# A change to a kernel

A Trainium2 kernel in raw Bass. Each change is traced through the code before it is run; then its result is given, and at the end why.

## The inputs

From the reference program:

~~~python
D_MODEL = 1024
BATCH = 1
SEQ = 512
DEPTH = 1
A_HEADS = 4
A_HEAD_DIM = 128
IDX_HEADS = 8
IDX_DIM = 64
TOPK_MAX = 256
B_HEADS = 4
B_KEY_DIM = 128
B_VAL_DIM = 128
B_CHUNK = 64
C_HEADS = 4
C_Q_RANK = 384
C_KV_RANK = 256
C_NOPE = 128
C_ROPE = 64
C_V = 128
ROPE_THETA = 10000.0
REL_BUCKETS = 32
REL_MAX_DIST = 128
D_FF = -(-8 * D_MODEL // (3 * 256)) * 256
QBLOCK = 128
EPS = 1e-6
N_BRANCH = 3
NEG_BIG = -1e30
LB_FLOOR = 1e-30
A_WIDTH = A_HEADS * A_HEAD_DIM
B_WIDTH = B_HEADS * B_VAL_DIM
C_WIDTH = C_HEADS * C_V
IN_SPLITS = (A_HEADS * A_HEAD_DIM, A_HEAD_DIM, A_HEAD_DIM,
             IDX_HEADS * IDX_DIM, IDX_DIM, IDX_HEADS,
             B_HEADS * B_KEY_DIM, B_HEADS * B_KEY_DIM,
             B_HEADS * B_VAL_DIM, B_HEADS * B_VAL_DIM,
             C_Q_RANK, C_KV_RANK, C_ROPE,
             N_BRANCH * D_MODEL)
IN_COLS = sum(IN_SPLITS)
ATTN_WIDTH = 512
N_HEADS = 8
HEAD_DIM = 64
N_KV_GROUPS = 2
HEADS_PER_GROUP = N_HEADS // N_KV_GROUPS
def setup_inputs(seed=0):
    out = dict(first_inputs(seed))
    for name, value in second_inputs(seed + 1).items():
        if name != "x":
            out[name + "_2"] = value
    return out
def setup_inputs(seed=0):
    import zlib
    import numpy as np
    out = dict(_drawn_inputs(seed))
    spreads = {}
    factors = {'mla_q_norm': 8.0,
     'mla_kv_norm': 8.0,
     'hgrn_out_norm': 8.0,
     'attn_norm': 4.16,
     'ffn_norm': 5.251,
     'final_norm': 2.828,
     'b_ada_2': 8.0,
     'norm_g_2': 8.0,
     'q_norm_g_2': 8.0,
     'k_cmp_norm_g_2': 8.0,
     'k_slc_norm_g_2': 8.0,
     'k_win_norm_g_2': 8.0,
     'cmp_pos_k_2': 8.0,
     'cmp_pos_v_2': 8.0,
     'cmp_w1_k_2': 5.345,
     'cmp_w2_k_2': 5.165,
     'ssm_a_re_2': 64.0,
     'ssm_a_im_2': 64.0,
     'ssm_log_dt_2': 64.0,
     'ssm_b_re_2': 64.0,
     'ssm_b_im_2': 64.0,
     'ssm_c_re_2': 64.0,
     'ssm_c_im_2': 64.0,
     'glu_w_2': 3.237,
     'glu_b_2': 180.244}
    for name, (base, spread) in spreads.items():
        noise = np.random.default_rng([zlib.crc32(name.encode()), seed]).standard_normal(out[name].shape)
        drawn = base * np.exp(spread * noise) if base else spread * noise
        out[name] = __import__('jax').numpy.asarray(drawn.astype(out[name].dtype))
    for name, factor in factors.items():
        out[name] = (out[name] * factor).astype(out[name].dtype)
    return out
~~~

## The kernel

This version passes the check below. Parts that the changes do not touch are left out, as marked.

~~~python
import itertools
import math
import numpy as np
from concourse import mybir
F32 = mybir.dt.float32
I32 = mybir.dt.int32
BF16 = mybir.dt.bfloat16
F32R = mybir.dt.float32r
ALU = mybir.AluOpType
ACT = mybir.ActivationFunctionType
AX = mybir.AxisListType
P = 128
# ... lines 13 to 15 left out
KD = D // P
# ... lines 17 to 19 left out
CHUNK = 2048
SLOTS = 4
PIECE = 1024
PIECES = 4
# ... lines 24 to 26 left out
NCMP = (T - 32) // 16 + 1
# ... lines 28 to 109 left out
assert sum(k for _, k in PLACES) == len(BESIDE)
# ... lines 111 to 118 left out
    return sum(k for _, k in PLACES[:i])
def width(parts):
# ... lines 121 to 126 left out
    beside = {f"rows1_{n}": [tile, tile] for n in ("bi0", "bi1")}
# ... lines 128 to 132 left out
    for i, (n, _) in enumerate(BESIDE):
# ... lines 134 to 158 left out
    at = {n: i for i, (n, _) in enumerate(plan())}
# ... lines 160 to 238 left out
SMALL = {"g_attn": 8, "g_ffn": 8, "g_final": 8, "g_cq": 3, "g_ckv": 2, "g_ob": 1, "g_2": 8, "b_ada": 24, "c2": 8,
         "glu_b": 4, "ssm_d": 16, "rel": 16, "rel_before": 16, "rel_last": 16, "g_q": 64, "g_kc": 64, "g_ks": 64, "g_kw": 64, "pos_k": 32, "w2_k": 128,
         "pos_v": 32, "w2_v": 128, "a_re": 16, "a_im": 16, "log_dt": 16}
CONST = {"ident": P, "ones": P, "misc": 4, "causal": P, "level": (LEVELS + 1) * P, "reset": T, "time": STEPS_N, "same": 32, "invf": 32,
         "cos2": P, "sin2": P, "cmp_neg": NT * CSLOT, "cmp_ok": NT * CSLOT, "least": 1}
def offsets(sizes):
    at, out = 0, {}
# ... lines 246 to 251 left out
        self.count, self.known, self.named = {}, known, {}
# ... lines 253 to 258 left out
    def at(self, name):
        return self.known[name] if self.known is not None else 1
def two_blocks_kernel(nc, wstream, ssm, xT, consts, small, pos_row, pos_col, pos_key, gated, outT, known):
    tally = Tally(known)
    up, at = tally.up, tally.at
# ... lines 264 to 270 left out
    heads = sb("heads", PIECES * PIECE)
# ... lines 272 to 274 left out
    rows = sb("rows", 24 * P)
# ... lines 276 to 281 left out
    chosen = sb("chosen", NT * (NT + 1) // 2 * P, BF16)
# ... lines 283 to 285 left out
    stat = sb("stat", 512)
# ... lines 287 to 289 left out
    ring_r, h_r, wide_r = rounded("ring", SLOTS * CHUNK), rounded("h_sb", KD * T), rounded("wide", 5760)
    heads_r, x_r = rounded("heads", PIECES * PIECE), rounded("x_sb", KD * T)
    work_r, tiles_r = rounded("work", 4608), rounded("tiles", 22 * T)
    X = x_sb[:, :].rearrange("p (k t) -> p k t", k=KD)
    H = h_sb[:, :].rearrange("p (k t) -> p k t", k=KD)
    TL = tiles[:, :].rearrange("p (k t) -> p k t", k=22)
    ROW = rows[:, 0:NT * 712].rearrange("p (n c) -> p n c", n=NT)
    coff, _ = offsets(CONST)
    soff, _ = offsets(SMALL)
# ... lines 299 to 306 left out
    score = nc.alloc_psum_tensor("score", [P, 4 * T], F32)
    sums_ = nc.alloc_psum_tensor("sum", [P, 2 * T], F32)
    U = [nc.alloc_psum_tensor(f"turn{i}", [P, T], F32) for i in range(2)]
    S = [score[:, z * T:(z + 1) * T] for z in range(2)]
    G = [sums_[:, T:2 * T], score[:, 2 * T:3 * T], score[:, 3 * T:4 * T]]
    O = [sums_[:, 0:T]]
    PAIR = [score[:, 0:2 * T], score[:, 2 * T:4 * T]]
    OUT = [sums_[:, 0:T], sums_[:, T:2 * T]]
    def part(t, a, n, **shape):
        v = t[:, a:a + n]
        return v.rearrange("p (k t) -> p k t", **shape) if shape else v
# ... lines 318 to 336 left out
    EIGHTHS = [(key, o) for key in range(NT) for o in range(8)]
    BIAS_BANKS = [[S[0], S[1]], [U[0], U[1]]]
# ... lines 339 to 354 left out
    def upto(n):
        return n * (n + 1) // 2 * P
    H_HEAD = part(wide_r, 0, KD * T, k=KD)
    H_REST = h_r[:, :].rearrange("p (k t) -> p k t", k=KD)
# ... lines 359 to 362 left out
    XG_HEAD = [part(probs_r, z * T, T) for z in range(4)] + [part(wide_r, (8 + z) * T, T) for z in range(2)]
# ... lines 364 to 382 left out
    KT2 = part(rows, 0, 4 * T, k=4)
# ... lines 384 to 389 left out
    KC2, KCB, VB = part(rows, 2688, 256, k=2), part(rows, 2944, 128, k=2), TL[:, 0, :]
# ... lines 391 to 415 left out
    WIDE_HEAD = H_REST
    WIDE_REST = [TL_REST[:, 6 + k if k < 4 else k - 2, :] for k in range(KD)]
# ... lines 418 to 432 left out
    CK = [v.rearrange("p (j a c) -> p j a c", j=16, a=STEP + 1) for v in (part(rows, 0, 2560), part(heads, 0, 2560))]
# ... lines 434 to 441 left out
    SC = {n: stat[:, 240 + 16 * i:256 + 16 * i] for i, n in enumerate(
# ... lines 443 to 447 left out
    gain_in, first_in, const_in, small_in, pos_in, x_in = sem("gain_in"), sem("first_in"), sem("const_in"), sem("small_in"), sem("pos_in"), [sem(f"x{i}_in") for i in range(4)]
    slot_in = [sem(f"slot{i}_in") for i in range(SLOTS)]
    gemm_full, gemm_done = sem("gemm_full"), sem("gemm_done")
    score_full, score_done = sem("score_full"), sem("score_done")
    turn_full, turn_done = sem("turn_full"), sem("turn_done")
    sum_full, sum_done = sem("sum_full"), sem("sum_done")
# ... lines 454 to 457 left out
    act_step, dve_step, pool_step = sem("act_step"), sem("dve_step"), sem("pool_step")
# ... lines 459 to 463 left out
    pieces, piece_of = [], {}
    for n_, parts_ in plan():
# ... lines 466 to 471 left out
    def chunk(name, t=ring):
        i = chunk_at[name]
        return t[:, (i % SLOTS) * CHUNK:(i % SLOTS) * CHUNK + chunks[i][1]]
    WOUT2 = piece_of["wout2_0"][0][0]
    def head_piece(p):
        return heads_r[:, p % PIECES * PIECE:p % PIECES * PIECE + pieces[p][2]]
# ... lines 478 to 498 left out
    with block:
        @block.sync
        def _(sp):
            sp.dma_start(sml[:, 0:KD], small[:, 0:KD]).then_inc(gain_in, 16)
            sp.dma_start(x_sb[:, 0:2 * T], xT[:, 0:2 * T]).then_inc(x_in[0], 16)
            for i, (name, cols) in enumerate(chunks):
# ... lines 505 to 515 left out
                if name == "rows2_s":
                    sp.wait_ge(gemm_full, at("full sums final 1"))
# ... lines 518 to 531 left out
                if name == "rows2_w":
                    sp.wait_ge(gemm_done, at("have u"))
# ... lines 534 to 547 left out
            for j in range(4, KD):
                sp.wait_ge(turn_done, at(f"added out {j}"))
# ... lines 550 to 552 left out
        def _(pe):
            seen, sums = set(), [0]
# ... lines 555 to 560 left out
            def gemm_bank():
                n = tally.count.get("gemm_full", 0)
                if n >= 3:
                    pe.wait_ge(gemm_done, n - 2)
# ... lines 565 to 571 left out
            def turn_bank():
                n = tally.count.get("turn_full", 0)
                if n >= 2:
# ... lines 575 to 577 left out
                    else:
                        pe.wait_ge(turn_done, n - 1 - others)
                return U[n % 2]
            def sum_bank():
                n = sums[0]
                sums[0] += 1
                if n >= 1:
                    pe.wait_ge(sum_done, n)
                return O[0]
            def product(out, pairs, ready=None):
                for i, (l, r) in enumerate(pairs):
                    if ready:
                        pe.wait_ge(ready[0], at(ready[1][i]))
                    mm = pe.matmul(out, l, r, start=(i == 0), stop=(i == len(pairs) - 1))
                return mm
            split_seen = set()
            def triple(out, name, c, n, ah, ar, start, stop, last=False, moving=False):
                p, c0, _ = [v for v in piece_of[name] if v[1] <= c][-1]
                if p not in split_seen:
                    split_seen.add(p)
                    pe.wait_ge(dve_step, at(f"split {p}"))
# ... lines 599 to 607 left out
            def split_tile(out, name, c, acts, ready=None, halves=False):
                n = len(acts)
                for k, (ah, ar) in enumerate(acts):
                    if ready:
                        pe.wait_ge(dve_step, at(ready[k]))
# ... lines 613 to 646 left out
            def run(units, n=None):
                for _ in (units if n is None else itertools.islice(units, n)):
                    pass
# ... lines 650 to 675 left out
            def square_sums(name, sums, ready, tiles_=range(NT)):
                b = gemm_bank()
                pe.wait_ge(dve_step, at(ready))
                for z, src in enumerate(sums):
                    for i, n in enumerate(tiles_):
# ... lines 681 to 683 left out
                up(gemm_full, f"full sums {name}")
            def spread(name, i=0, s=slice(0, T)):
                b = turn_bank()
# ... lines 687 to 694 stand in the diff
                        if k == KD - 1:
                            yield mm
            def turn(name, blocks, ready):
                b = turn_bank()
                pe.wait_ge(*ready)
                for src, r, dst in blocks:
# ... lines 701 to 707 stand in the diff
                    if i < last:
                        n, h = items[i]
                        cols = (n + 1) * P
                        b = score_bank()
                        pairs = [(q[:, n * P:(n + 1) * P], k[:, 0:cols]) for q, k in zip(query(h), key(h))]
                        for j, (l, r) in enumerate(pairs):
                            mm = pe.matmul(b[:, 0:cols], l, r, start=(j == 0), stop=False)
                        if masked is None:
                            mm = pe.matmul(b[:, n * P:cols], ident_b[:, :], causal_b[:, :], start=False, stop=True)
                        else:
                            mm = pe.matmul(b[:, 0:cols], ident_b[:, :], masked(n), start=False, stop=True)
                        mm.then_inc(score_full, 1)
                        up(score_full, f"full {name} score {i}")
                    if 1 <= i <= last:
                        n, h = items[i - 1]
                        b = turn_bank()
                        pe.wait_ge(score_done, at(f"{name} probs {i - 1}"))
                        for j in range(n + 1):
                            mm = pe.transpose(b[:, j * P:(j + 1) * P],
                                              probs[:, (i - 1) % 2 * T + j * P:(i - 1) % 2 * T + (j + 1) * P], ident)
                        mm.then_inc(turn_full, 1)
# ... lines 729 to 739 stand in the diff
                        up(sum_full, f"{name} summed {i - 2}")
                    if beside is not None:
                        beside(i)
                    if i >= 3 and items[i - 3][1] == heads - 1:
                        n = items[i - 3][0]
                        turn(f"{name} o {n}", [(work[:, j * P:(j + 1) * P], P, j * P) for j in range(4)],
                             (sum_done, at(f"{name} o {n}")))
            def rows_out(name, cols, acts, w, kt, used):
                for n in range(NT):
                    b = gemm_bank()
                    product(b[:, 0:cols], [(acts(k)[:, n * P:(n + 1) * P], w(k)) for k in range(kt)]).then_inc(gemm_full, 1)
# ... lines 751 to 758 stand in the diff
            pe.wait_ge(first_in, 16)
            square_sums("attn", [H[:, 0, :]], "summed attn")
            units = split_units("proj1", PROJ1, raw, first=1, last=2)
            run(units, 2)
            spread("attn")
            run(units)
            run(split_rows("rows1_av", 200, raw))
            run(split_units("proj1", PROJ1, acts1, first=2, ready=[f"split attn {k}" for k in range(KD)]))
            pe.wait_ge(const_in, 16)
            units = split_units("proj1b", PROJ1B, acts1)
            pe.wait_ge(gemm_done, at("tile ik 0"))
            pe.wait_ge(turn_done, tally.count["turn_full"])
# ... lines 771 to 782 left out
            units = itertools.chain(*[split_rows(f"rows1_bi{z}", 256, acts1) for z in range(2)], split_units("proj1g", PROJ1G, acts1),
# ... lines 784 to 790 left out
            for h in range(4):
                q, k = TL[:, 9 + h, :], TL[:, h, :]
                pe.wait_ge(gemm_done, at("tile bq 3"))
                pe.wait_ge(act_step, at("keys rec"))
                def blocks(name, pairs, ready):
                    b = turn_bank()
                    if ready is not None:
                        pe.wait_ge(dve_step, at(ready))
                    for j, (l, r) in enumerate(pairs):
                        mm = pe.matmul(b[:, j * P:(j + 1) * P], l, r, start=True, stop=True)
                    mm.then_inc(turn_full, 1)
                    up(turn_full, name)
# ... lines 803 to 814 left out
                pe.wait_ge(turn_done, at(f"rec weights {h}"))
                pe.wait_ge(gemm_done, at("have bi"))
# ... lines 817 to 826 left out
            pe.wait_ge(turn_done, at("ckvT"))
# ... lines 828 to 850 left out
            pe.wait_ge(turn_done, at("qpeT"))
            pe.wait_ge(gemm_done, at("have vc"))
# ... lines 853 to 858 left out
            for i, (key, o) in enumerate(EIGHTHS):
                if i == 0:
                    pe.wait_ge(score_done, tally.count["score_full"])
                elif i == 1:
                    pe.wait_ge(turn_done, tally.count["turn_full"])
                else:
                    pe.wait_ge(bias_done, i - 1)
                for g in range(4 * o, 4 * o + 4):
                    by = STEP_OF[g % 4]
                    pe.wait_ge(*{"act": (act_step, at(f"signs {i} {g}") if by == "act" else 0), "dve": (dve_step, at(f"steps {i}")),
# ... lines 869 to 875 left out
                        mm = pe.matmul(dst[:, :, g % 4 * 16:g % 4 * 16 + 16], l, REL[by == "act"].rearrange("p (z c) -> p z c", z=3),
                                       start=True, stop=True)
                    mm.then_inc({"act": signs_used, "dve": steps_used, "pool": pool_used}[by], 1)
# ... lines 879 to 886 stand in the diff
                b = turn_bank()
                first = branch[2 - b_]
                split_product(b[:, :], f"up_{u // 4}", u % 4 * 4 * P, [(OUT_HEAD[first + k], TL_REST[:, first + k, :]) for k in range(4)],
                              None if j else [f"split out {first + k}" for k in range(4)]).then_inc(turn_full, 1)
                up(turn_full)
                if u % 4 == 3:
                    tally.named[f"used up_{u // 4}"] = tally.count["turn_full"]
            acts = [(XG_HEAD[k], H_REST[:, k, :]) for k in range(KD)]
            mixed = [(H_HEAD[:, k, :], TL_REST[:, MIX[k], :]) for k in range(KD)]
            for j in range(8):
                b = turn_bank()
                split_product(b[:, :], f"wout_{j // 2}", j % 2 * KD * P, mixed,
                              None if j else [f"split mixed {k}" for k in range(KD)]).then_inc(turn_full, 1)
# ... lines 900 to 902 left out
            outs = [gemm_bank(), turn_bank()]
# ... lines 904 to 909 left out
            pe.wait_ge(dve_step, at("summed ffn"))
# ... lines 911 to 914 left out
            for j in range(1, NFF):
                b = gemm_bank()
                split_product(b[:, :], f"ff_{j}", 0, acts).then_inc(gemm_full, 1)
# ... lines 918 to 924 left out
                split_product(b[:, :], f"ff_{j}", KD * P, acts).then_inc(turn_full, 1)
# ... lines 926 to 928 left out
            def split_down(out, j, z):
                for k in range(11):
                    i = 11 * z + k
                    if j == 0:
                        pe.wait_ge(dve_step, at(f"split hidden {i}"))
# ... lines 934 to 955 left out
            pe.wait_ge(dve_step, at("ada summed"))
# ... lines 957 to 970 left out
            def u_half(j, hf):
                b = gemm_bank()
                w = have(f"proj2_{j // 2}").rearrange("p (c k n) -> p c k n", c=2, k=KD)
                product(b[:, HALVES[hf]], [(w[:, j % 2, k, :], H[:, k, HALVES[hf]]) for k in range(KD)],
                        None if j else (act_step, [f"normed block2 {k} {hf}" for k in range(KD)])).then_inc(gemm_full, 1)
# ... lines 976 to 979 left out
            units = itertools.chain(*[row_units(f"rows2_{n}", width(parts), H) for n, parts in ROWS2], first)
# ... lines 981 to 1022 left out
            for b4 in range(5):
                if b4 < 4:
                    for z in range(2):
                        b = turn_bank()
                        pe.wait_ge(gemm_done, at(f"in weights {z} {b4}"))
# ... lines 1028 to 1037 left out
                if b4 >= 1:
                    i = b4 - 1
                    b = O[0]
                    pe.wait_ge(*((y_done, i) if i else (sum_done, sums[0])))
# ... lines 1042 to 1052 left out
            def compress(kv):
                b = gemm_bank()
                pe.wait_ge(dve_step, at(f"blocks {kv}"))
                for i in range(2):
                    w = have(f"cmp_{kv}{i}").rearrange("p (l n) -> p l n", n=256)
                    for l in range(8):
                        mm = pe.matmul(b[0:2 * NCMP, 0:256], CB[kv][:, 8 * i + l, :], w[:, l, :], start=(i + l == 0), stop=(8 * i + l == 15))
                    mm.then_inc(gemm_full if i else cmp_used, 1)
                    up(gemm_full if i else cmp_used, f"used cmp_{kv}{i}")
                    yield
# ... lines 1063 to 1075 stand in the diff
                b = gemm_bank()
                product(b[:, :], [(w[:, k, j * P:(j + 1) * P], Y_BY_STEP[k]) for k in range(4)]).then_inc(gemm_full, 1)
                up(gemm_full)
                if j == 1:
# ... lines 1080 to 1084 left out
            compressing = compress("v")
# ... lines 1086 to 1090 left out
            def hidden_out(kv):
                b = turn_bank()
                pe.wait_ge(turn_done, at(f"hidden T {kv}"))
# ... lines 1094 to 1101 left out
            def compressed_scores():
                pe.wait_ge(turn_done, at("kcT"))
# ... lines 1104 to 1117 left out
            def compressed_sums(n):
                b = turn_bank()
                pe.wait_ge(turn_done, at(f"cmp probsT {n // 2}"))
# ... lines 1121 to 1125 left out
            def pair_scores(p):
                a_, n, hs = ROUNDS[p]
                cols = (n + 1) * P
                if p == 0:
                    pe.wait_ge(turn_done, at("qrT 3"))
                elif p == 1:
                    pe.wait_ge(gemm_done, at("hidden v"))
                elif p == CMP_AT + 1:
                    pe.wait_ge(dve_step, at("cmp masked"))
# ... lines 1135 to 1158 left out
            def pair_sums(p, q, first):
# ... lines 1160 to 1162 left out
                if h % 4 == 0:
                    if i < 8:
                        pe.wait_ge(*((y_done, 4) if i == 0 else (gemm_done, at("hidden v"))))
                    else:
                        pe.wait_ge(sum_done, at(f"pair o {i - 5}"))
                pe.wait_ge(turn_act if p in BY_ACT and first else turn_done, at(f"pair probsT {p} {first}"))
# ... lines 1169 to 1175 left out
            def wide_half(e, first):
                for k in range(4, KD) if first else range(4):
                    if first and e == 0:
                        pe.wait_ge(dve_step, at(f"split ssm {k - 4}"))
# ... lines 1180 to 1183 left out
            for p in range(len(ROUNDS) + 2):
                if p == CMP_AT:
                    compressed_scores()
                if p < len(ROUNDS):
                    pair_scores(p)
                if p >= 2:
# ... lines 1190 to 1203 stand in the diff
                    compressed_sums(CMP_SUMS.index(p))
                if p in ATT_TURNS:
                    turn_attention(ATT_TURNS.index(p))
# ... lines 1207 to 1215 left out
            for n in range(NT):
                pe.wait_ge(dve_step, at(f"split late {n}"))
# ... lines 1218 to 1220 left out
            acts = [(WIDE_HEAD[:, k, :], WIDE_REST[k]) for k in range(KD)]
            for j in range(4, 8):
                split_product(turn_bank()[:, :], f"wout2_{j // 2}", j % 2 * KD * P, acts).then_inc(turn_full, 1)
                up(turn_full)
        @block.scalar
        def _(act):
            def step(ins, name=None, sem_=act_step):
                n = up(sem_, name)
                ins.then_inc(sem_, 1)
                act.wait_ge(sem_, n)
# ... lines 1231 to 1237 left out
            def attention_exp(name, heads, logits=None, beside=None):
                for i in range(NT * heads):
# ... lines 1240 to 1242 left out
                    if i >= 2:
                        act.wait_ge(turn_full, at(f"full {name} turn {i - 2}"))
                    if h == 0 and n >= 2:
                        act.wait_ge(sum_done, at(f"{name} o {n - 2}"))
# ... lines 1247 to 1264 left out
            def head(name, dst, src):
                step(act.activation(dst, src, ACT.Identity), f"head {name}")
            def square(name, dst, src, scale=1.0):
                step(act.activation(dst, src, ACT.Square, scale=scale), f"squared {name}")
            def sums_out(name, n=NT):
                step(act.activation(SC["c"][:, 0:1], con("misc")[:, 1:2], ACT.Sqrt))
                k = drained[0]
                drained[0] += 1
                act.wait_ge(gemm_full, k + 1)
# ... lines 1274 to 1279 stand in the diff
                    act.wait_ge(x_in[k // 2], 16)
# ... lines 1281 to 1286 stand in the diff
            act.wait_ge(small_in, 16)
            dest = {"iq": 0, "ik": 4, "bf": 5, "bq": 9, "aq": 13, "ak": 17, "bg": 18}
            scales = {"bq": P ** -0.5, "aq": P ** -0.5, "bg": 0.5}
# ... lines 1290 to 1293 left out
            units = project(PROJ1)
# ... lines 1295 to 1299 left out
            for k in range(KD):
                act.wait_ge(dve_step, at(f"normed attn {k}"))
# ... lines 1302 to 1305 left out
            act.wait_ge(dve_step, at("rstd attn"))
            for n in range(NT):
                drain(ROW[:, n, 0:200], "have av" if n == NT - 1 else None, scale=ROOT[:, n:n + 1], cols=200)
# ... lines 1309 to 1312 left out
            units = project(PROJ1B)
# ... lines 1314 to 1340 left out
            def drains1():
                for z in range(2):
                    for n in range(NT):
                        drain(ROW[:, n, 200 + 256 * z:456 + 256 * z], "have bi" if (z, n) == (1, NT - 1) else None, cols=256)
# ... lines 1345 to 1376 left out
            units, ended = drains1(), [0]
            def drains(upto):
# ... lines 1379 to 1448 left out
            def signs(i):
                key, o = EIGHTHS[i]
# ... lines 1451 to 1591 left out
            units = drains2()
# ... lines 1593 to 1626 left out
            def hidden(kv):
                drain(HROW(kv)[0:2 * NCMP, :], f"hidden {kv}", func=ACT.Gelu_apprx_tanh, cols=256, rows_=2 * NCMP)
            hidden("k")
            for j in range(4):
                drain(H[:, 4 + j, :], f"glu {j}", func=ACT.Tanh, scale=0.5, bias=GLUB[:, j:j + 1])
# ... lines 1632 to 1637 left out
            def attention_head(n):
                act.wait_ge(dve_step, at(f"attn T {n}"))
                head(f"attn T {n}", WIDE_HEAD[:, 0:4, n * P:(n + 1) * P], TL[:, 6:10, n * P:(n + 1) * P])
            def second_turned(p):
                act.wait_ge(turn_full, at(f"full pair turn {p} 1"))
                if p >= 2:
                    act.wait_ge(sum_full, at(f"pair summed {ENDS[p - 2]}"))
                step(act.activation(PROBT(p, 1), U[(at(f"full pair turn {p} 1") - 1) % 2][:, 0:(ROUNDS[p][1] + 1) * P], ACT.Identity),
                     f"pair probsT {p} 1", turn_act)
            for p, (a_, n, hs) in enumerate(ROUNDS):
                act.wait_ge(dve_step, at(f"pair max {p}"))
                if p >= 2:
                    act.wait_ge(turn_full, at(f"full pair turn {p - 2} {bank_turns(p - 2)[-1][0]}"))
                for q, h in enumerate(hs):
                    i, c = item(p, q), 8 + p % 2 * 4 + q
                    if h % 4 == 0 and i >= 16:
                        act.wait_ge(sum_done, at(f"pair o {i - 13}"))
# ... lines 1655 to 1666 left out
                if p in WOUT2_HEADS:
                    if p == WOUT2_HEADS[0]:
                        act.wait_ge(turn_done, at("cmp added 3"))
# ... lines 1670 to 1676 left out
        def _(dve):
            def step(ins, name=None, sem_=dve_step):
                n = up(sem_, name)
                ins.then_inc(sem_, 1)
                dve.wait_ge(sem_, n)
            turned = [0]
            def split(name, x, head, rest):
                dve.wait_ge(act_step, at(f"head {name}"))
                tt(rest, x, head.bitcast(F32), ALU.subtract, f"split {name}")
            rested = [0]
            def weight_rests(n=1, upto=None):
                for p in range(rested[0], rested[0] + n if upto is None else upto):
                    name, c, cols = pieces[p]
                    dve.wait_ge(act_step, at(f"head {p}"))
# ... lines 1691 to 1715 left out
            def rms_scale(name, gain, heads, before=None):
                dve.wait_ge(act_step, at(f"root {name}"))
                dve.wait_ge(gemm_done, at(f"mean {name}"))
# ... lines 1719 to 1728 left out
            def add_squares(name, k, acc, x, last):
                dve.wait_ge(act_step, at(f"squared {name} {k}"))
                tt(acc, acc, x, ALU.add, last)
            def take_turn(name, dst, scalar=None, cols=T, rows_=P, view=None, eng=None):
                n = turned[0]
                turned[0] += 1
                dve.wait_ge(turn_full, n + 1)
                src = U[n % 2][0:rows_, 0:cols]
                if view is not None:
                    src = view(src)
                if scalar is None:
                    ins = dve.tensor_copy(dst, src)
                else:
                    ins = dve.tensor_scalar(dst, src, scalar, None, ALU.mult)
                step(ins, name, turn_done)
            def attention_max(name, heads, finish, take_o=None, biased=None, beside=None):
                items = [(n, h) for n in range(NT) for h in range(heads)]
                last = len(items)
                for i in range(last + 3):
# ... lines 1748 to 1761 left out
                    if 1 <= i <= last:
                        n, h = items[i - 1]
                        if i - 1 >= 2:
                            dve.wait_ge(sum_full, at(f"{name} summed {i - 3}"))
# ... lines 1766 to 1780 left out
            def sum_out(fill, write):
                dve.wait_ge(sum_full, at(fill))
                write(O[0])
            def probs_over_sums(name, dst, heads):
                def finish(n):
                    last = (n + 1) * heads - 1
                    dve.wait_ge(score_done, at(f"{name} probs {last}"))
                    r = stat[:, 16 + (n % 2) * 8:16 + (n % 2) * 8 + heads]
# ... lines 1789 to 1795 stand in the diff
                    step(dve.tensor_tensor(dst(n).rearrange("p (h d) -> p h d", h=heads), o3, rb, ALU.mult),
                         f"{name} o {n}", sum_done)
                return finish
            def o_to_tiles(name, first):
                def take(n):
# ... lines 1801 to 1815 stand in the diff
            rms_scale("attn", lambda k: sm("g_attn")[:, k:k + 1], X_HEAD, before=lambda: weight_rests(2))
            weight_rests(2)
            dve.wait_ge(gemm_done, at("have av"))
            tt(ROW[:, :, 128:136], ROW[:, :, 128:136], ROOT.unsqueeze(2).broadcast_to([P, NT, 8]), ALU.mult)
# ... lines 1820 to 1848 left out
            for i in range(TOPK // 8):
# ... lines 1850 to 1852 left out
                if i == 4:
                    dve.wait_ge(act_step, at("rec ln"))
# ... lines 1855 to 1858 left out
            dve.wait_ge(act_step, at("rec floor"))
# ... lines 1860 to 1867 left out
            dve.wait_ge(gemm_done, at("tile bq 3"))
            dve.wait_ge(act_step, at("keys rec"))
# ... lines 1870 to 1875 left out
            def rec_cross(h):
                dve.wait_ge(act_step, at(f"rec ends {h}"))
# ... lines 1878 to 1883 left out
            def rec_mean(h):
                r = stat[:, 32 + h:48:4]
                dve.wait_ge(act_step, at(f"squared rec {h}"))
# ... lines 1887 to 1895 left out
            for h in range(4):
# ... lines 1897 to 1920 left out
                for l in range(LEVELS):
# ... lines 1922 to 1924 left out
                    dve.wait_ge(act_step, at(f"rec e {h} {l}"))
# ... lines 1926 to 1933 left out
                    if h == 1 and l < 4:
                        dve.wait_ge(gemm_done, at(f"tanh bg {l}"))
# ... lines 1936 to 1938 left out
                    if (h, l) == (2, 5):
                        dve.wait_ge(act_step, at("squared latents"))
# ... lines 1941 to 1976 left out
            dve.wait_ge(act_step, at("trig"))
# ... lines 1978 to 2028 left out
            def steps(i):
                key, o = EIGHTHS[i]
# ... lines 2031 to 2036 left out
            for i, (key, o) in enumerate(EIGHTHS):
# ... lines 2038 to 2041 left out
                for n in range(key, NT, 2):
                    lo, count = upto(n) + key * P + 16 * o, min(2, NT - n)
                    parts_ = BIAS_BANKS[i % 2][(n - key) // 2].rearrange("p (e c) -> p e c", e=2)[:, 0:count, 0:192]
                    parts_ = parts_.rearrange("p e (z t h) -> p e h t z", z=3, h=4)
# ... lines 2046 to 2060 left out
            attention_max("dsa", 4, probs_over_sums("dsa", lambda n: work[:, 0:T], 4), o_to_tiles("dsa", 13), biased, beside=beside_dsa)
# ... lines 2062 to 2203 left out
            def fold_out_weights():
                t1, t2, c0, c1 = cols32("t1"), cols32("t2"), CK[0][:, :, 0, :], CK[1][:, :, 0, :]
# ... lines 2206 to 2225 left out
            def squares_final(k):
                if k == 1:
                    dve.wait_ge(act_step, at("squared block2 0"))
# ... lines 2229 to 2242 left out
            def last_summed(hf):
                s = HALVES[hf]
                for z, name in enumerate(("final", "block2")):
                    dve.wait_ge(act_step, at(f"squared {name} 7 {hf}"))
                    tt(SQ[z][:, s], SQ[z][:, s], SQ[4 + z][:, s], ALU.add, f"summed final 7 {hf}" if z else None)
            def half_rstd(hf):
                s = slice(2 * hf, 2 * hf + 2)
                mean, mean2, root, root2 = MEANS[:, 0, s], MEANS[:, 1, s], ROOT[:, s], ROOT2[:, s]
                dve.wait_ge(act_step, at(f"root final {hf}"))
                dve.wait_ge(gemm_done, at(f"mean final {hf}"))
# ... lines 2253 to 2257 left out
                dve.wait_ge(act_step, at(f"root block2 {hf}"))
# ... lines 2259 to 2310 left out
            for b in range(4):
                s_, c_, t1, wr, wi = SSM("sin", b), SSM("cos", b), SSM("t1"), SSM("wr"), SSM("wi")
                sr, si = SSM("sr", b), SSM("si", b)
                dve.wait_ge(act_step, at(f"waves {b}"))
# ... lines 2315 to 2338 left out
            dve.wait_ge(gemm_done, at("have rows2"))
# ... lines 2340 to 2366 left out
            def blocks(kv, tile):
                pos = sm(f"pos_{kv}")
                dve.wait_ge(swapped[kv], 32)
                for e, g, hf in itertools.product(range(2), range(2), range(2)):
                    r = slice(64 * e, 64 * e + 64)
                    src = (TL[r, tile, :] if e == g else SWAPPED[kv][r, :]).rearrange("p (n l) -> p l n", l=16)
                    tt(CB[kv][r, 8 * hf:8 * hf + 8, g * NCMP:(g + 1) * NCMP], src[:, e:16:2, hf:hf + NCMP],
                       pos[r, 16 * hf + e:16 * hf + 16:2].unsqueeze(2).broadcast_to([64, 8, NCMP]), ALU.add,
                       f"blocks {kv}" if e and g and hf else None)
            dve.wait_ge(gemm_done, at("have vcr 0"))
# ... lines 2377 to 2391 stand in the diff
                step(dve.tensor_copy(GB[z], R2[:, :, 1024 + z:1048:3]), "branch logits" if z == 2 else None)
            take_turn("hidden T k", HIDK[:, :, 0:2 * NCMP], cols=P, view=lambda v: v.rearrange("p (k t) -> p k t", k=2)[:, :, 0:2 * NCMP])
            for j in range(4):
                if j % 2 == 0:
# ... lines 2396 to 2401 stand in the diff
                stt(TL[:, 2 + j, :].rearrange("p (m a) -> p a m", a=STEP), H[:, 4 + j, :].rearrange("p (a m) -> p a m", a=STEP), 1.0,
                    TL[:, 10 + j, :].rearrange("p (a m) -> p a m", a=STEP), ALU.add, ALU.mult, "ssm out" if j == 3 else None)
                if j == 2:
# ... lines 2405 to 2410 stand in the diff
            cn = con("cmp_neg").rearrange("p (n t) -> p n t", n=NT)
            ck = con("cmp_ok").rearrange("p (n t) -> p n t", n=NT)
            s4 = CMP_P.rearrange("p (n h t) -> p n h t", n=NT, h=8)
            s3 = CMP_P.rearrange("p (k t) -> p k t", t=CSLOT)
            m32, r32 = stat[:, 256:288], stat[:, 288:320]
            def compressed(p):
# ... lines 2417 to 2432 left out
                if p == 2:
# ... lines 2434 to 2436 left out
                    for z in range(4):
                        r = slice(32 * z, 32 * z + 32)
                        step(dve.tensor_copy(VB[r, :].rearrange("p (g d) -> p g d", g=2)[:, :, 64 * z:64 * z + 64],
                                             U[m % 2][r, 0:P].rearrange("p (g d) -> p g d", g=2)),
                             None, turn_done if z == 3 else dve_step)
                    dve.wait_ge(pool_step, at("rstd kc"))
                    tt(kr, kr, stat[0:NCMP, 32:34].unsqueeze(2).broadcast_to([NCMP, 2, 64]), ALU.mult)
# ... lines 2444 to 2457 stand in the diff
                    m = CMP_TURNS.index(p)
                    take_turn(f"cmp probsT {m}", CMP_T[:, m * T:(m + 1) * T])
                if p in CMP_SUMS:
                    m, n = turned[0], CMP_SUMS.index(p)
                    turned[0] += 1
                    dve.wait_ge(turn_full, m + 1)
                    step(dve.tensor_tensor(ATT[:, n, :], U[m % 2][:, :], ATT[:, n, :], ALU.add), f"cmp added {n}", turn_done)
            def pair_finish(i):
# ... lines 2466 to 2471 left out
                dve.wait_ge(sum_full, at(f"pair summed {i}"))
# ... lines 2473 to 2479 left out
            def attention_rest(n):
                cols = slice(n * P, (n + 1) * P)
                dve.wait_ge(act_step, at(f"head attn T {n}"))
                tt(tiles_r[:, 6 * T:10 * T].rearrange("p (k t) -> p k t", k=4)[:, :, cols], TL[:, 6:10, cols],
                   WIDE_HEAD[:, 0:4, cols].bitcast(F32), ALU.subtract, f"split late {n}")
            def take_attention(n):
# ... lines 2486 to 2488 left out
                dve.wait_ge(gemm_done, at("have za"))
# ... lines 2490 to 2493 left out
            for p in range(len(ROUNDS) + 2):
                if p == CMP_AT:
                    dve.wait_ge(score_full, at("full cmp"))
                    tt(s4, PAIR[p % 2].rearrange("p (n h t) -> p n h t", n=NT, h=8),
                       cn.unsqueeze(2).broadcast_to([P, NT, 8, CSLOT]), ALU.add, "cmp masked")
                if p < len(ROUNDS):
                    cols, heads_ = (ROUNDS[p][1] + 1) * P, len(ROUNDS[p][2])
                    dve.wait_ge(score_full, at(f"full pair {p}"))
                    if p >= 2:
                        dve.wait_ge(score_done, at(f"pair probs {ENDS[p - 2]}"))
                    c = 8 + p % 2 * 4
# ... lines 2505 to 2510 stand in the diff
                    for bank in bank_turns(p - 1):
                        k_, c = len(bank) * (ROUNDS[p - 1][1] + 1) * P, at_head(p - 1, bank[0])
                        if p - 1 in BY_ACT and bank[0]:
                            turned[0] += 1
                            continue
                        take_turn(f"pair probsT {p - 1} {bank[0]}", part((probs, probsT)[(p - 1) % 2], c, k_), cols=k_)
# ... lines 2517 to 2542 left out
        def _(pool):
            def step(ins, name=None):
                n = up(pool_step, name)
                ins.then_inc(pool_step, 1)
                pool.wait_ge(pool_step, n)
            pool.wait_ge(const_in, 16)
            half = con("misc")[:, 0:1]
            for name, v in (("rec 0", stat[:, 32:48:4]), ("rec 1", stat[:, 33:48:4]), ("latents", stat[:, 48:56]), ("rec 2", stat[:, 34:48:4]),
# ... lines 2551 to 2553 left out
                if name == "q":
                    pool.wait_ge(dve_step, at("key steps"))
# ... lines 2556 to 2570 left out
            pool.wait_ge(act_step, at("cmp exp"))
# ... lines 2572 to 2604 left out
~~~

## The check

Each version is built for the chip and then run in the instruction-level simulator with its race detector on. The run must end, and the outputs must be finite and agree with the reference within bounds. A version can fail by a data race, a semaphore race, a deadlock, NaN or inf, wrong values, a read of memory that it has not written, or a refusal by the build. The simulator fills memory that was never written with NaN and refuses most reads of bytes that still belong to an earlier tile.

## Change 1, to the kernel above

~~~diff
--- before.py
+++ after.py
@@ -687,8 +687,22 @@
                 pe.wait_ge(dve_step, at(f"diagonal {name}"))
                 pe.matmul(b[:, s], ones, DIAG[i][:, s], start=True, stop=True).then_inc(turn_full, 1)
                 up(turn_full)
-            def split_pair(outs, names, acts, ready):
-                for k, (ah, ar) in enumerate(acts):
+            def split_pair(outs, names, acts, ready, heads_first=0):
+                parts_ = [[v for v in piece_of[name] if v[1] <= c][-1] for name, c in names]
+                for b, (p, c0, _), (name, c) in zip(outs, parts_, names) if heads_first else ():
+                    pe.wait_ge(act_step, at(f"head {p}"))
+                    for k, (ah, ar) in enumerate(acts[:heads_first]):
+                        w = head_piece(p)[:, c - c0 + k * P:c - c0 + (k + 1) * P]
+                        pe.wait_ge(act_step, at(f"head raw {k}"))
+                        pe.matmul(b[:, :], w, ah, start=(k == 0), stop=False)
+                        pe.wait_ge(dve_step, at(ready[k]))
+                        pe.matmul(b[:, :], w, ar, start=False, stop=False)
+                for b, (p, c0, _), (name, c) in zip(outs, parts_, names) if heads_first else ():
+                    split_seen.add(p)
+                    pe.wait_ge(dve_step, at(f"split {p}"))
+                    for k, (ah, ar) in enumerate(acts[:heads_first]):
+                        pe.matmul(b[:, :], chunk(name, ring_r)[:, c + k * P:c + (k + 1) * P], ah, start=False, stop=False)
+                for k, (ah, ar) in list(enumerate(acts))[heads_first:]:
                     pe.wait_ge(dve_step, at(ready[k]))
                     for b, (name, c) in zip(outs, names):
                         mm = triple(b[:, :], name, c + k * P, P, ah, ar, k == 0, k == KD - 1, k == KD - 1)
@@ -701,7 +715,8 @@
                     mm = pe.transpose(b[0:src.shape[1], dst:dst + r], src, ident[0:r, 0:r])
                 mm.then_inc(turn_full, 1)
                 up(turn_full, f"full turn {name}")
-            def attention(name, heads, query, key, value, width, masked=None, beside=None):
+            def attention(name, heads, query, key, value, width, masked=None, beside=None, other=None):
+                made_by = sums[0]
                 items = [(n, h) for n in range(NT) for h in range(heads)]
                 last = len(items)
                 for i in range(last + 3):
@@ -729,11 +744,18 @@
                         up(turn_full, f"full {name} turn {i - 1}")
                     if 2 <= i <= last + 1:
                         n, h = items[i - 2]
-                        if h == 0:
-                            b = sum_bank()
+                        if h == 0 and other is None:
+                            to_ = sum_bank()
+                        elif h == 0:
+                            sums[0] += 1
+                            if n == 1:
+                                pe.wait_ge(gemm_done, other - 2)
+                            else:
+                                pe.wait_ge(sum_done, made_by + max(n - 1, 0))
+                            to_ = G[other % 3] if n % 2 else O[0]
                         pe.wait_ge(turn_done, at(f"{name} probsT {i - 2}"))
                         for j in range(n + 1):
-                            mm = pe.matmul(O[0][:, h * width:(h + 1) * width],
+                            mm = pe.matmul(to_[:, h * width:(h + 1) * width],
                                            probsT[:, (i - 2) % 2 * T + j * P:(i - 2) % 2 * T + (j + 1) * P],
                                            value(h, j), start=(j == 0), stop=(j == n))
                         mm.then_inc(sum_full, 1)
@@ -751,8 +773,11 @@
                     up(gemm_full)
             raw = [(RAW_HEAD[:, k, :], RAW_REST[:, k, :]) for k in range(KD)]
             acts1 = [(X_HEAD[:, k, :], H_REST[:, k, :]) for k in range(KD)]
+            pe.wait_ge(x_in[0], 16)
+            for _ in range(3):
+                pe.matmul(U[1][:, 0:256], X[:, 0, 0:P], X[:, 1, 0:256], start=True, stop=True)
             outs = [G[0], G[1]]
-            for mm in split_pair(outs, [("proj1_0", 0), ("proj1_0", KD * P)], raw, [f"split raw {k}" for k in range(KD)]):
+            for mm in split_pair(outs, [("proj1_0", 0), ("proj1_0", KD * P)], raw, [f"split raw {k}" for k in range(KD)], 2):
                 mm.then_inc(gemm_full, 1)
                 up(gemm_full)
             tally.named["used proj1_0"] = tally.count["gemm_full"]
@@ -879,8 +904,9 @@
                 run(units, BESIDE_BIAS[i])
             pe.wait_ge(bias_done, len(EIGHTHS))
             pe.wait_ge(dve_step, at("chosen 3"))
+            tally.named["other sums dsa"] = tally.count["gemm_full"] + 1
             attention("dsa", 4, lambda h: [TL[:, 13 + h, :]], lambda h: [TL[:, 17, :]],
-                      lambda h, j: ROW[:, j, 0:128], P, masked=lambda n: chosen[:, upto(n):upto(n + 1)],
+                      lambda h, j: ROW[:, j, 0:128], P, masked=lambda n: chosen[:, upto(n):upto(n + 1)], other=tally.count["gemm_full"] + 1,
                       beside=lambda i: i in DSA_AT and beside(f"dsa {DSA_AT.index(i)}"))
             branch = (5, 9, 13)
             for u, (j, b_) in enumerate(GATES):
@@ -1063,13 +1089,14 @@
             def hidden_turn(kv):
                 turn(f"hidden {kv}", [(HROW(kv)[0:2 * NCMP, k * P:(k + 1) * P], 2 * NCMP, 64 * k) for k in range(2)],
                      (gemm_done, at(f"hidden {kv}")))
-            run(units, 2)
+            run(units, 3)
+            assert next(units, "ended") == "ended"
+            compressing = compress("k")
             for i in range(4):
                 turn(f"k2 {i}", [(K2(i)[:, n, :], P, n * P) for n in range(NT)], (dve_step, at("k roped")))
-                if i % 2:
-                    run(units, 1)
-            assert next(units, "ended") == "ended"
-            run(compress("k"))
+                if i == 1:
+                    run(compressing, 1)
+            run(compressing)
             w = have("glu").rearrange("p (k n) -> p k n", k=4)
             pe.wait_ge(y_in, 16 * 16)
             for j in range(4):
@@ -1190,14 +1217,14 @@
                     for heads_ in bank_turns(p - 2):
                         for q in heads_:
                             pair_sums(p - 2, q, heads_[0])
+                if p == 3:
+                    turn("kc", [(KC2[0:NCMP, g, :], NCMP, 32 * g) for g in range(2)], (dve_step, at("kc normed")))
                 if 1 <= p <= len(ROUNDS):
                     pair_turns(p - 1)
                 if p == 0:
                     hidden_turn("v")
                 if p in (1, 2):
                     hidden_out("kv"[p - 1])
-                if p == 3:
-                    turn("kc", [(KC2[0:NCMP, g, :], NCMP, 32 * g) for g in range(2)], (dve_step, at("kc normed")))
                 if p in CMP_TURNS:
                     compressed_turn(CMP_TURNS.index(p))
                 if p in CMP_SUMS:
@@ -1274,6 +1301,8 @@
                 step(act.activation(ROOT, G[k % 3][:, 0:NT], ACT.Sqrt, bias=con("misc")[:, 1:2], scale=1.0 / D), f"root {name}")
                 step(act.activation(MEAN[:, 0:n], G[k % 3][:, 0:n], ACT.Identity, bias=con("misc")[:, 1:2], scale=1.0 / D),
                      f"mean {name}", gemm_done)
+            act.wait_ge(dve_step, at("begun"))
+            step(act.activation(SC["c"][:, 0:1], stat[:, 60:61], ACT.Square))
             act.wait_ge(gain_in, 16)
             for k in range(KD):
                 if k % 2 == 0:
@@ -1281,6 +1310,7 @@
                 step(act.activation(RAW_HEAD[:, k, :], X[:, k, :], ACT.Identity, scale=sm("g_attn")[:, k:k + 1]), f"head raw {k}")
                 if k == 1:
                     weight_heads(2)
+            for k in range(KD):
                 square(f"attn {k}", H[:, k, :], X[:, k, :])
             weight_heads(2)
             act.wait_ge(first_in, 16)
@@ -1789,7 +1819,8 @@
                     step(dve.reciprocal(r, r))
                     dve.wait_ge(sum_full, at(f"{name} summed {last}"))
                     w = T // heads
-                    o3 = O[0][:, :].rearrange("p (h d) -> p h d", h=heads)
+                    from_ = G[at(f"other sums {name}") % 3] if name == "dsa" and n % 2 else O[0]
+                    o3 = from_[:, :].rearrange("p (h d) -> p h d", h=heads)
                     rb = r.unsqueeze(2).broadcast_to([P, heads, w])
                     if n:
                         dve.wait_ge(turn_full, at(f"full turn {name} o {n - 1}"))
@@ -1801,15 +1832,16 @@
                     take_turn(f"{name} oT {n}", TL[:, first:first + 4, n * P:(n + 1) * P],
                               view=lambda v: v.rearrange("p (j t) -> p j t", j=4))
                 return take
+            step(dve.memset(stat[:, 60:61], 0.0), "begun")
             dve.wait_ge(gain_in, 16)
             for k in range(KD):
                 dve.wait_ge(act_step, at(f"head raw {k}"))
                 stt(RAW_REST[:, k, :], X[:, k, :], sm("g_attn")[:, k:k + 1], RAW_HEAD[:, k, :].bitcast(F32), ALU.mult, ALU.subtract, f"split raw {k}")
                 if k == 1:
                     weight_rests(2)
-                    dve.wait_ge(act_step, at("squared attn 0"))
-                if k:
-                    add_squares("attn", k, H[:, 0, :], H[:, k, :], "summed attn" if k == KD - 1 else None)
+            dve.wait_ge(act_step, at("squared attn 0"))
+            for k in range(1, KD):
+                add_squares("attn", k, H[:, 0, :], H[:, k, :], "summed attn" if k == KD - 1 else None)
             weight_rests(2)
             dve.wait_ge(first_in, 16)
             dve.wait_ge(small_in, 16)
@@ -2377,15 +2409,13 @@
             blocks("k", 0)
             for i in range(2):
                 take_turn(None, KT2[:, i, :])
-            blocks("v", 1)
-            for i in range(2, 4):
-                take_turn(None, KT2[:, i, :])
-            for cleared in (VB, part(rows, 2176, 512), part(rows, 2944, 128)):
-                step(dve.memset(cleared, 0.0), "cleared" if cleared is VB else None)
             for n in range(NT):
                 qv, qd = [v[:, n, 0:512].rearrange("p (h t) -> p h t", h=8) for v in (R2, QR)]
                 cb, sb_ = [v[:, n:n + 1, :].broadcast_to([P, 8, 32]) for v in (cos2, sin2)]
                 rope(qv[:, :, 0:32], qv[:, :, 32:64], cb, sb_, ta, tb, qd[:, :, 0:32], qd[:, :, 32:64], name="q roped" if n == NT - 1 else None)
+                if n == 0:
+                    for i in range(2, 4):
+                        take_turn(None, KT2[:, i, :])
             dve.wait_ge(gemm_done, at("have zs"))
             dve.wait_ge(y_in, 16 * 16)
             for z in range(3):
@@ -2396,6 +2426,7 @@
                     for i in (j, j + 1):
                         take_turn(f"qrT {i}", TL[:, 18 + i, :])
                 if j == 0:
+                    blocks("v", 1)
                     zs4 = tiles[:, 10 * T:14 * T]
                     stt(zs4, zs4, 0.5, tiles[:, 14 * T:18 * T], ALU.mult, ALU.mult)
                 dve.wait_ge(gemm_done, at(f"glu {j}"))
@@ -2405,6 +2436,8 @@
                     dve.wait_ge(act_step, at("branch gates"))
                     for z in range(3):
                         ts(GB[z], GB[z], 0.5, 0.5, ALU.mult, ALU.add)
+            for cleared in (VB, part(rows, 2176, 512), part(rows, 2944, 128)):
+                step(dve.memset(cleared, 0.0))
             for j in range(4):
                 take_turn(f"qT {j}", TL[:, 14 + j, :])
             kr = KCRAW[0:NCMP, :].rearrange("p (g t) -> p g t", g=2)
@@ -2444,14 +2477,6 @@
                     for d in range(2):
                         tt(KC2[0:NCMP, :, 64 * d:64 * d + 64], kr,
                            sm("g_kc")[0:NCMP, :].unsqueeze(1).broadcast_to([NCMP, 2, 64]), ALU.mult, "kc normed" if d else None)
-                if p == 3:
-                    m = turned[0]
-                    turned[0] += 1
-                    dve.wait_ge(turn_full, m + 1)
-                    for e in range(2):
-                        r = slice(64 * e, 64 * e + 64)
-                        step(dve.tensor_copy(KCB[r, :, 32 * e:32 * e + NCMP], U[m % 2][r, 0:64].rearrange("p (g t) -> p g t", g=2)[:, :, 0:NCMP]),
-                             "kcT" if e else None, turn_done if e else dve_step)
                 if p == CMP_AT + 1:
                     step(dve.tensor_reduce(m32, s3, AX.X, ALU.max), "cmp max")
                 if p in CMP_TURNS:
@@ -2505,6 +2530,14 @@
                     step(dve.tensor_reduce(stat[:, c:c + heads_].rearrange("p (s e) -> p e s", e=2),
                                            PAIR_OF(p).rearrange("p (e s t) -> p e s t", e=2, s=heads_ // 2)[:, :, :, 0:cols], AX.X, ALU.max, negate=True),
                          f"pair max {p}")
+                if p == 3:
+                    m = turned[0]
+                    turned[0] += 1
+                    dve.wait_ge(turn_full, m + 1)
+                    for e in range(2):
+                        r = slice(64 * e, 64 * e + 64)
+                        step(dve.tensor_copy(KCB[r, :, 32 * e:32 * e + NCMP], U[m % 2][r, 0:64].rearrange("p (g t) -> p g t", g=2)[:, :, 0:NCMP]),
+                             "kcT" if e else None, turn_done if e else dve_step)
                 if 1 <= p <= len(ROUNDS):
                     if p >= 3:
                         dve.wait_ge(sum_full, at(f"pair summed {ENDS[p - 3]}"))
~~~

### Trace

1. The diff, hunk by hunk.
- `split_pair` gains `heads_first`: PE waits on `act_step` and `dve_step`, head pieces, ring rests, banks G[0] and G[1].
- `attention` gains `other`: odd blocks go to G[other % 3], with waits on `gemm_done` and `sum_done`.
- PE start: wait `x_in[0]`, three matmuls into U[1], then `heads_first=2`.
- dsa call: `other` = gemm_full count + 1, recorded as "other sums dsa".
- Compression: `run(units, 3)`, then `compress("k")` split around the K2 turns.
- PE pair loop: the "kc" turn moves before `pair_turns`.
- ACT: a Square of stat column 60 into SC["c"]; squares move after all raw heads.
- DVE: `from_` selects the sum bank; a memset of stat 60; the square adds move after the splits.
- DVE: `blocks("v", 1)`, the K2 takes 2 and 3, and the three clears move later; the name "cleared" goes.
- DVE: the kcT copy moves from `compressed` to after "pair max 3".

2. `heads_first`. The names are ("proj1_0", 0) and ("proj1_0", 1024). PIECE = 1024 = KD*P, so the expected parts are pieces 0 and 1 (the piece-building lines are partly left out). For G[0]: k=0 takes head columns 0:128 with `start=True`; k=0 rest; k=1 takes 128:256 with start False. G[1] does the same with piece 1. The second loop waits for `split {p}` and adds weight rest times head for k=0,1. The last loop runs k=2..7; `triple` gets `k == 0` False, and stop at k=7. Every k contributes all three products, once per bank. G[0] and G[1] are different PSUM banks, so G[1]'s start cannot clear G[0]'s bits, which the Trainium skill's PSUM page limits to one bank.

3. Can these waits cycle? ACT makes head raw 0, head raw 1, then `weight_heads(2)`, before any PE result. DVE makes split raw 0, split raw 1, then `weight_rests(2)`. PE needs exactly those, and neither producer waits for PE there. Adding p to `split_seen` goes with an actual wait in the same loop. No cycle.

4. Squares. ACT now writes H[:, k, :] for k=0..7 after all heads. DVE waits "squared attn 0", then `add_squares` waits "squared attn k" for 1..7 and names "summed attn" at 7. The names keep their writers. The earlier code interleaved square k with raw heads still live, so the destinations were already held side by side. Moving both later drops no ordering.

5. Start-up matmuls. `x_in[0]` covers x_sb columns 0:2T, which are k=0 and 1, and the operands are X[:,0,0:128] and X[:,1,0:256]. Output is 256 fp32, half a bank. Nobody reads these products from U[1] before the next write there, also a PE write with start. Do later writers of X meet this read? They follow PE results such as the gemm_full behind "mean attn", issued later on the in-order PE. Bytes are loaded and ordered.

6. ACT Square. `step(dve.memset(stat[:, 60:61], 0.0), "begun")` precedes, and `act.wait_ge(dve_step, at("begun"))` holds the read. The printed stat uses near it are 32:48 and 48:56. SC["c"] column 0 is rewritten by ACT itself, after a step that waits.

7. Alternating sums. Let c be the gemm count and m = `made_by`. Block 0 waits sum_done m, bank O[0]. Block 1 waits gemm_done c-1, bank G[(c+1)%3]. That bank's last gemm was index c-2, whose drain brings gemm_done to c-1, so the wait is exact. Block 2 waits m+1, meaning DVE has read block 0 from O[0]. Within this attention sum_done is raised only by `"{name} o {n}"`, in order. `sums[0]` still gains 4, so later waits on it keep their values.

8. Reader. DVE uses `G[at("other sums dsa") % 3]` for odd n, and the name holds the same c+1. Each head's chain of j finishes before the next head's start in that bank, so a cleared bit harms nothing. `to_` is separate from `b`, which the score and turn parts reassign. After block 3, PE waits for "dsa o 3" before its turn, so any gemm after the attention comes after the read.

9. Could a gemm run inside the dsa attention through `beside`? One gemm, index c, would take another bank. A second, index c+1, would take the same bank while sums are in it. The body of PE's `beside` is left out, so this stays open. The +1 fits at most one such gemm.

10. Units. Before, pulls were 2+1+1 and then "ended", so the count was at most 4, with short pulls tolerated. Now 3 are pulled and the assertion requires the end. With exactly 4 units the build would stop. The unit list is built from `ROWS2` and `first`, which are left out.

11. `compress("k")` split. It takes a gemm bank and waits "blocks k". DVE does `blocks("k", 0)` before taking K2 turns 0 and 1, so PE's first half after turn 1 is served. Turns 2 and 3 use U banks freed by takes 0 and 1. DVE then ropes n=0 and takes 2 and 3. The open G bank is not shared with turns. Whether rope n=0 writes into K2 bytes depends on QR and the temporaries, whose lines are left out.

12. `blocks("v", 1)` at j=0, after takes qrT 0 and 1. PE's `compress("v")` is created only after the glu loop. It would deadlock if it ran before qrT 1 was issued; those five lines are left out. Storage of SWAPPED and CB is also unseen; TL 1 has no printed writer in between (qrT goes to 18, 19 and ssm out to 2..5).

13. Clears. VB is TL 0, read by `blocks("k")` earlier. Rows 2944:3072 are KCB, written at p=3, later. Rows 2176:2688 raise the real question: is HIDK, filled by "hidden T k" before the clear, inside them? KT2 ends at 2048 and KC2 starts at 2688. HIDK, with a 64-column stride over k=2, needs 128 columns, which 2048:2176 fits exactly; 512 columns fit a v layout padded over four 32-row groups. That is an inference from sizes, not a printed line. No printed wait names "cleared", so dropping the name orphans nothing visible.

14. The "kc" turn. PE at p=3: pair_scores(3), pair_sums(1), kc, pair_turns(2). DVE at p=3: pair max 3, kc copy, then probsT 2. Both sides have kc before pair 2, so `turned` and the U parity agree. "kc normed" is made at p=2 from hidden_out v, which PE issues at p=2, so nothing waits on a later item. The second copy carries turn_done, after the first copy's own wait. The KCB memset is earlier on DVE, each step waiting for itself.

15. Weighing. Every printed order closes. What remains is unseen: gemms inside `beside`, the unit count, and storage of HIDK, QR and SWAPPED. Riskiest is the odd-block sum in G[other % 3], closed by `pe.wait_ge(gemm_done, other - 2)` before, and by PE's wait for "dsa o 3" after. The forecast is a pass.

Verdict before the run: it passes the check (chance of passing: 73 in 100).

### Result

The version passed the check.

## Why change 1 passed

A near version failed with a data race:

~~~text
PsumBankConflict: PSUM bank conflict (core 0): DVE READ(turn1) and the earlier PE WRITE(turn1) both use PSUM bank 7, partitions 0-31, and nothing orders them: the earlier instruction is PE instruction #1661 and engine DVE is only synchronized with PE instructions through #1660.
Prior Instruction I-2336 :  PE Matmult wait:S[turn_done]>=55 out=[dt.float32@turn1_set+128:[[512, 128], [1, 128]]] in=[dt.float32@wide_set+2688:[[5760, 128], [1, 128]], dt.float32@probsT_set+512:[[1024, 128], [1, 128]]] start_tensor_calc=True stop_tensor_calc=True tile_size=(128, 128) tile_position=(0, 0)  update:S[sum_full]++1
[cut]
~~~

From that version to this one:

~~~diff
--- before.py
+++ after.py
@@ -746,5 +746,5 @@
                         n, h = items[i - 2]
                         if h == 0 and other is None:
-                            b = sum_bank()
+                            to_ = sum_bank()
                         elif h == 0:
                             sums[0] += 1
@@ -753,8 +753,8 @@
                             else:
                                 pe.wait_ge(sum_done, made_by + max(n - 1, 0))
-                            b = G[other % 3] if n % 2 else O[0]
+                            to_ = G[other % 3] if n % 2 else O[0]
                         pe.wait_ge(turn_done, at(f"{name} probsT {i - 2}"))
                         for j in range(n + 1):
-                            mm = pe.matmul(b[:, h * width:(h + 1) * width],
+                            mm = pe.matmul(to_[:, h * width:(h + 1) * width],
                                            probsT[:, (i - 2) % 2 * T + j * P:(i - 2) % 2 * T + (j + 1) * P],
                                            value(h, j), start=(j == 0), stop=(j == n))
~~~

The place that could most easily have broken is the name of the sum bank in `attention`. The passing kernel wrote to `O[0][:, h * width:...]` directly, so rebinding `b` could not hurt. Once the bank alternates, it is chosen only at `h == 0` but used for every head, while the turn part runs `b = turn_bank()` earlier in each trip up to `i == last`. `to_ = sum_bank()` and `to_ = G[other % 3] if n % 2 else O[0]` keep the choice across trips.

The near version kept it in `b`. At h=0 the assignment follows `turn_bank()`, so it holds; at h=1 `b` is again the fresh U bank. The message fits: the matmul writes `turn1_set+128` (h=1, width 128), reads `probsT_set+512` (item 1, T=512), has start and stop both True (n=0), and updates `sum_full`. DVE reads turn1, likely the take of that turn's transposes, and is ordered only through #1660, while the sum matmul is #1661. The other operand is in `wide_set`, whereas the dsa value is in `ROW`, a view of `rows`; so the failing call is likely another attention with `other=None`. The deciding rule comes from the code, a name rebound in each trip; the skill's PSUM page says that two engines in one bank and quadrant collide.

On a chip. No chip run of this version is shown, and a pass in the simulator leaves that open.

The trace in hindsight. The forecast was right. Step 8 decided it: "`to_` is separate from `b`, which the score and turn parts reassign", the very point where the near version fails, though given one clause and not run through h=1.

Step 14 is false in "made at p=2 from hidden_out v": `kc normed` is computed from `kr`, a view of `KCRAW`; the hidden_out v turn feeds `VB` and only precedes it on DVE.

The counts in step 7 (c-1, m+1) recount correctly. Steps 9 to 13 left doubts on unprinted lines, and 13 guessed HIDK's place. The pass settles that at most 3 units remained in step 10, and that no deadlock, race or wrong value arose in the simulator from steps 9, 11, 12 and 13.

To carry over. When a fixed output bank becomes a variable chosen only on the first head, follow that name through every other assignment in the same loop, and run the second head by hand.
